# A change to a kernel

A Trainium2 kernel in Tile. Each change is traced through the code before it is run; then its result is given, and at the end why.

## The inputs

From the reference program:

~~~python
D_MODEL = 1024
BATCH = 1
SEQ = 512
DEPTH = 2
HEAD_DIM = 64
BLOCK = 128
A_GROUPS = ((128, 1), (512, 4), (2048, 16))
A_HEADS = 8
A_TOTAL_HEADS = len(A_GROUPS) * A_HEADS
B_Q_HEADS = 8
B_KV_HEADS = 2
B_WINDOW = 128
C_HEADS = 8
C_Q_RANK = 256
C_KV_RANK = 128
C_NOPE = 64
C_ROPE = 32
C_V = 64
ROPE_BASE = 10000.0
REL_BUCKETS = 32
REL_MAX_DIST = 2048
N_REL_HEADS = A_TOTAL_HEADS + B_Q_HEADS
N_BRANCH = 3
BRANCH_WIDTH = 512
D_FF = 2816
CONV_WIDTH = 3
ALPHA = (2 * DEPTH) ** 0.25
BETA = (8 * DEPTH) ** -0.25
LN_EPS = 1e-5
RMS_EPS = 1e-6
NEG = -1e30
A_QKV_COLS = len(A_GROUPS) * 3 * A_HEADS * HEAD_DIM
B_Q_COLS = B_Q_HEADS * HEAD_DIM
B_KV_COLS = 2 * B_KV_HEADS * HEAD_DIM
C_DQ_COLS = C_Q_RANK
C_DKV_COLS = C_KV_RANK + C_ROPE
GATE_COLS = N_BRANCH * D_MODEL
D_IN = IN_SPLITS[-1] + GATE_COLS
kernel_name = "hybrid_dilated_swa_mla_convglu_block"
_drawn_inputs = setup_inputs
def setup_inputs(seed: int = 0) -> dict:
    key = jax.random.key(seed)
    ks = jax.random.split(key, 20)
    f32 = jnp.float32
    nrm = lambda k, shape, scale: jax.random.normal(k, shape, f32) * scale
    return {
        'x': jax.random.normal(ks[0], (BATCH, SEQ, D_MODEL), f32),
        'rel_table': nrm(ks[1], (REL_BUCKETS, N_REL_HEADS), 0.2),
        'w_in': nrm(ks[2], (DEPTH, D_MODEL, D_IN), D_MODEL ** -0.5),
        'b_gate': nrm(ks[3], (DEPTH, GATE_COLS), 0.01),
        'sinks': nrm(ks[4], (DEPTH, B_Q_HEADS), 0.5),
        'q_norm_g': 1.0 + nrm(ks[5], (DEPTH, C_Q_RANK), 0.05),
        'kv_norm_g': 1.0 + nrm(ks[6], (DEPTH, C_KV_RANK), 0.05),
        'w_uq': nrm(ks[7], (DEPTH, C_Q_RANK, C_HEADS * (C_NOPE + C_ROPE)), C_Q_RANK ** -0.5),
        'w_ukv': nrm(ks[8], (DEPTH, C_KV_RANK, C_HEADS * (C_NOPE + C_V)), C_KV_RANK ** -0.5),
        'w_branch': nrm(ks[9], (DEPTH, N_BRANCH, BRANCH_WIDTH, D_MODEL), BRANCH_WIDTH ** -0.5 * BETA),
        'w_out': nrm(ks[10], (DEPTH, D_MODEL, D_MODEL), D_MODEL ** -0.5 * BETA),
        'ln1_g': 1.0 + nrm(ks[11], (DEPTH, D_MODEL), 0.05),
        'ln1_b': nrm(ks[12], (DEPTH, D_MODEL), 0.01),
        'w_ffn_up': nrm(ks[13], (DEPTH, D_MODEL, 2 * D_FF), D_MODEL ** -0.5),
        'conv_w': nrm(ks[14], (DEPTH, CONV_WIDTH, 2 * D_FF), CONV_WIDTH ** -0.5),
        'conv_b': nrm(ks[15], (DEPTH, 2 * D_FF), 0.01),
        'w_ffn_down': nrm(ks[16], (DEPTH, D_FF, D_MODEL), D_FF ** -0.5 * BETA),
        'ln2_g': 1.0 + nrm(ks[17], (DEPTH, D_MODEL), 0.05),
        'ln2_b': nrm(ks[18], (DEPTH, D_MODEL), 0.01),
    }
def setup_inputs(seed=0):
    import zlib
    import numpy as np
    out = dict(_drawn_inputs(seed))
    spreads = {}
    factors = {'rel_table': 8.0,
     'b_gate': 8.0,
     'sinks': 8.0,
     'q_norm_g': 8.0,
     'kv_norm_g': 8.0,
     'w_uq': 2.96,
     'ln1_b': 3.887,
     'conv_b': 8.0,
     'ln2_b': 4.029}
    for name, (base, spread) in spreads.items():
        noise = np.random.default_rng([zlib.crc32(name.encode()), seed]).standard_normal(out[name].shape)
        drawn = base * np.exp(spread * noise) if base else spread * noise
        out[name] = __import__('jax').numpy.asarray(drawn.astype(out[name].dtype))
    for name, factor in factors.items():
        out[name] = (out[name] * factor).astype(out[name].dtype)
    return out
~~~

## The kernel

This version passes the check below.

~~~python
import math
from collections import deque
from contextlib import ExitStack
import numpy as np
import concourse.bass as bass
import concourse.tile as tile
from concourse import mybir
from concourse._compat import with_exitstack
from concourse.masks import make_identity
F32 = mybir.dt.float32
F32R = mybir.dt.float32r
AF = mybir.ActivationFunctionType
ALU = mybir.AluOpType
AX = mybir.AxisListType
DVE = mybir.EngineType.DVE
P = 128
D = 1024
S = 512
KT = D // P
NT = S // P
DEPTH = 2
D_FF = 2816
ALPHA = (2 * DEPTH) ** 0.25
LN_EPS = 1e-5
RMS_EPS = 1e-6
NEG = -1e30
C_SCALE = 96.0 ** -0.5
UNIT = 24 * 0.218
SPAN = 3.5 * UNIT
COL_B = 4608
COL_BKV = COL_B + 512
COL_CQ = COL_BKV + 256
COL_CKV = COL_CQ + 256
COL_G = COL_CKV + 160
TABS = (384, 256, 256, 384)
def dap(base, offset, dims):
    return bass.AP(tensor=base.tensor, offset=base.offset + offset, ap=[list(d) for d in dims])
class Weights:
    AHEAD_LOAD, AHEAD_SPLIT = 4, 2
    def __init__(self, nc, raw_pool, pool, specs):
        self.nc, self.raw_pool, self.pool, self.specs = nc, raw_pool, pool, specs
        self.raw, self.parts = {}, {}
        self.loaded = self.split_to = self.used = 0
    def load(self, upto):
        while self.loaded < min(upto, len(self.specs)):
            raw = self.raw_pool.tile([P, 1024], F32, name="wraw", tag="raw")
            for dst, src in self.specs[self.loaded][2]:
                self.nc.sync.dma_start(dst(raw), src)
            self.raw[self.loaded] = raw
            self.loaded += 1
    def split(self, upto):
        nc = self.nc
        while self.split_to < min(upto, len(self.specs)):
            i = self.split_to
            self.load(i + 1)
            _, n, _, pool = self.specs[i]
            raw = self.raw.pop(i)
            tag = "w" if pool is None else "s"
            hi, lo = ((pool or self.pool).tile([P, 1024], F32R, name=nm, tag=tag) for nm in ("whi", "wlo"))
            nc.scalar.activation(hi[:, :n], raw[:, :n], AF.Copy)
            nc.vector.tensor_tensor(lo[:, :n], raw[:, :n], hi[:, :n].bitcast(F32), ALU.subtract)
            self.parts[i] = (hi, lo)
            self.split_to += 1
    def next(self, key, kts, n):
        i = self.used
        assert self.specs[i][0] == key and self.specs[i][1] == kts * n, (self.specs[i], key)
        self.used += 1
        self.split(i + 1)
        self.load(i + 1 + self.AHEAD_LOAD)
        self.split(i + 1 + self.AHEAD_SPLIT)
        return tuple(a[:, :kts * n].rearrange("p (k n) -> p k n", k=kts) for a in self.parts.pop(i))
class Attention:
    def __init__(self):
        self.queue, self.scored, self.turned = deque(), deque(), deque()
        self.budget = 0.0
        self.span, self.end = SPAN, None
    def step(self):
        more = bool(self.queue)
        if self.turned:
            self.turned.popleft().values()
        if len(self.scored) > (1 if more else 0):
            item = self.scored.popleft()
            item.turn()
            self.turned.append(item)
        if more:
            item = self.queue.popleft()
            item.scores()
            self.scored.append(item)
    def items(self):
        return (*self.queue, *self.scored, *self.turned)
    def left(self):
        return sum(i.cost for i in self.queue) + 0.5 * (len(self.scored) + len(self.turned))
    def gap(self, time):
        if self.end is not None:
            self.end -= time
            self.span = max(self.end, UNIT)
        self.budget = min(self.budget + time * self.left() / self.span, 4.0)
        while self.items() and self.budget > 0.0:
            self.budget -= self.queue[0].cost if self.queue else 0.5
            self.step()
    def drain(self, test=lambda item: True):
        while any(test(i) for i in self.items()):
            self.step()
@with_exitstack
def hybrid_trunk(ctx: ExitStack, tc: tile.TileContext, I, out):
    nc = tc.nc
    cp = ctx.enter_context(tc.tile_pool(name="cp", bufs=1))
    xp = ctx.enter_context(tc.tile_pool(name="xp", bufs=1))
    rawp = ctx.enter_context(tc.tile_pool(name="rawp", bufs=4))
    wp = ctx.enter_context(tc.tile_pool(name="wp", bufs=6))
    sp = ctx.enter_context(tc.tile_pool(name="sp", bufs=22))
    tp = ctx.enter_context(tc.tile_pool(name="tp", bufs=2))
    dp = ctx.enter_context(tc.tile_pool(name="dp", bufs=1, space=bass.MemoryType.DRAM))
    ps = ctx.enter_context(tc.tile_pool(name="ps", bufs=1, space=bass.MemoryType.PSUM))
    def bank(tag, bufs, name):
        return ps.tile([P, 512], F32, name=name, tag=tag, bufs=bufs)
    def mm_bank(name):
        return bank("mm", 3, name)
    def pt_bank(name):
        return bank("pt", 2, name)
    def s_bank(name):
        return bank("sc", 2, name)
    def o_bank(name):
        return bank("o", 1, name)
    def four_banks(name, c):
        if c:
            return [mm_bank(name) if t < 3 else o_bank(name) for t in range(NT)]
        return [s_bank(name) if t < 2 else pt_bank(name) for t in range(NT)]
    def slot(name, dtype=F32):
        return sp.tile([P, 1024], dtype, name=name, tag="s")
    def mm3(o, lh, ll, rh, rl, start, stop):
        nc.tensor.matmul(o, lh, rh, start=start, stop=False)
        nc.tensor.matmul(o, lh, rl, start=False, stop=False)
        nc.tensor.matmul(o, ll, rh, start=False, stop=stop)
    def split_to(hi, lo, src, scale=None):
        if scale is None:
            nc.scalar.activation(hi, src, AF.Copy)
            nc.vector.tensor_tensor(lo, src, hi.bitcast(F32), ALU.subtract)
        else:
            nc.scalar.activation(hi, src, AF.Copy, scale=scale)
            nc.vector.scalar_tensor_tensor(lo, src, scale, hi.bitcast(F32), op0=ALU.mult, op1=ALU.subtract)
    specs = []
    def col_chunk(key, w, row0, ncols_w, c0, n, k0=0, kts=KT, pool=None):
        src = dap(w, row0 * ncols_w + k0 * P * ncols_w + c0, [[ncols_w, P], [P * ncols_w, kts], [1, n]])
        specs.append((key, kts * n, [(lambda r: r[:, :kts * n].rearrange("p (k n) -> p k n", k=kts), src)], pool))
    D_IN = I["w_in"].shape[-1]
    N_UP = 2 * D_FF
    KF = D_FF // P
    HALVES = ((0, 11), (11, 22))
    MIXERS = (0, 1, 2)
    GATES = [(i, f) for i in MIXERS for f in range(KT)]
    GATE_LEAD = 2
    A_JOBS = [(0, 0), (0, 1), (0, 2), (1, 1), (1, 2), (1, 0)]
    def plan(l):
        w_in, r_in = I["w_in"], l * D
        def win(key, c0, n, k0=0, kts=KT, pool=None):
            col_chunk((l, key), w_in, r_in, D_IN, c0, n, k0=k0, kts=kts, pool=pool)
        for k in range(0, KT, 2):
            win(("lat", k), COL_CQ, 416, k, 2, sp if k < 6 else None)
        for j, (hf, g) in enumerate(A_JOBS):
            c0 = g * 1536 + hf * 256
            for k in (0, 4):
                win((j, "v", k), c0 + 1024, 256, k, 4)
            for c in range(2):
                for nm, o in (("q", 0), ("k", 512)):
                    win((j, nm, c), c0 + o + c * P, P)
        win("bk", COL_BKV, P)
        win("bv", COL_BKV + P, P)
        for i in range(4):
            pieces = []
            for kv in range(2):
                src = dap(w_in, r_in * D_IN + COL_B + kv * 256 + i * 64, [[D_IN, P], [P * D_IN, KT], [1, 64]])
                pieces.append((lambda r, o=kv * 64: r.rearrange("p (k n) -> p k n", k=KT)[:, :, o:o + 64], src))
            specs.append(((l, "bq", i), 1024, pieces, None))
        for n in range(len(GATES) + GATE_LEAD):
            if n < len(GATES):
                i, f = GATES[n]
                win(("g", i, f), COL_G + i * D + f * P, P)
            if n >= GATE_LEAD:
                i, f = GATES[n - GATE_LEAD]
                if f % 2 == 0:
                    if i != 1:
                        col_chunk((l, "br", i, f), I["w_branch"], (l * 3 + i) * 512, D, f * P, 256, kts=4)
                        continue
                    pieces = []
                    for h in range(2):
                        src = dap(I["w_branch"], ((l * 3 + i) * 512 + h * 256) * D + f * P,
                                  [[D, 64], [64 * D, 4], [1, 256]])
                        pieces.append((lambda r, o=h * 64: r[o:o + 64].rearrange("p (k n) -> p k n", k=4), src))
                    specs.append(((l, "br", i, f), 1024, pieces, None))
        for c in range(2):
            for k in range(0, KT, 2):
                col_chunk((l, "wo", c, k), I["w_out"], l * D, D, c * 512, 512, k0=k, kts=2, pool=sp if c else None)
        for h0, h1 in HALVES:
            for f in range(h0, h1):
                col_chunk((l, "ug", f), I["w_ffn_up"], l * D, N_UP, f * P, P)
                col_chunk((l, "uv", f), I["w_ffn_up"], l * D, N_UP, D_FF + f * P, P)
            for c in range(2):
                for k in range(h0, h1, 2):
                    col_chunk((l, "dn", c, k), I["w_ffn_down"], l * D_FF, D, c * 512, 512, k0=k,
                              kts=min(2, h1 - k), pool=sp if (h1, c) == (KF, 1) and k >= h1 - 3 else None)
    for l in range(DEPTH):
        plan(l)
    W = Weights(nc, rawp, wp, specs)
    ident = cp.tile([P, P], F32, name="ident")
    make_identity(nc, ident)
    mhalf = cp.tile([P, 2], F32, name="mhalf")
    nc.gpsimd.memset(mhalf, -0.5)
    xin = {}
    for t in range(NT):
        xin[t] = slot(f"xin{t}")
        nc.sync.dma_start(xin[t], I["x"][0, t * P:(t + 1) * P, :])
        if t == 0:
            W.load(4)
    rope_c = cp.tile([P, NT, 32], F32, name="rope_c")
    rope_s = cp.tile([P, NT, 32], F32, name="rope_s")
    nc.sync.dma_start(rope_c, I["rope_c"].rearrange("(t p) f -> p t f", p=P))
    nc.sync.dma_start(rope_s, I["rope_s"].rearrange("(t p) f -> p t f", p=P))
    cmask = cp.tile([P, 512], F32, name="cmask")
    nc.sync.dma_start(cmask, I["cmask"])
    tabs = []
    rel = cp.tile([33, 32], F32, name="rel")
    nc.vector.memset(rel, NEG)
    nc.sync.dma_start(rel[:32], I["rel_table"])
    hots = [slot("hot"), slot("hot")]
    nc.sync.dma_start(hots[0][:33, :896], I["onehot0"])
    nc.sync.dma_start(hots[1][:33, :384], I["onehot1"])
    def make_tables():
        for g, L in enumerate(TABS):
            c0 = sum(TABS[:g % 3])
            p = s_bank("pt_tab")
            nc.tensor.matmul(p[:8, :L], rel[:, g * 8:(g + 1) * 8], hots[g // 3][:33, c0:c0 + L], start=True, stop=True)
            ts_ = tp.tile([8, 384], F32, name="tab", tag="w2", bufs=4)
            nc.vector.tensor_copy(ts_[:, :L], p[:8, :L])
            td = dp.tile([8, L], F32, name=f"tabd{g}")
            nc.sync.dma_start(td, ts_[:, :L])
            rep = dp.tile([P, 8 * L], F32, name=f"rep{g}")
            nc.sync.dma_start(rep, dap(td, 0, [[0, P], [1, 8 * L]]))
            tabs.append(rep)
    def load_bias(g, starts):
        L = TABS[g]
        n = 256 if g in (0, 3) else P
        per = 4 // len(starts)
        b = slot("bias")
        v = b[:, :4 * n].rearrange("p (h k) -> p h k", h=4)
        for a, h0 in enumerate(starts):
            nc.sync.dma_start(v[:, a * per:(a + 1) * per],
                                dap(tabs[g], h0 * L + 127, [[8 * L - 1, P], [L, per], [1, n]]))
        return v
    def new_xT():
        return (xp.tile([P, KT, S], F32R, name="xh", tag="xh"), xp.tile([P, KT, S], F32R, name="xl", tag="xl"))
    def put_xT(xT, t, x_tok):
        late = []
        for half in range(2):
            p = pt_bank("xtp")
            for k in range(4):
                nc.tensor.transpose(p[:, k * P:(k + 1) * P], x_tok[:, (half * 4 + k) * P:(half * 4 + k + 1) * P], ident)
            pv = p.rearrange("p (k n) -> p k n", k=4)
            hi, lo = (a[:, half * 4:half * 4 + 4, t * P:(t + 1) * P] for a in xT)
            nc.scalar.activation(hi, pv, AF.Copy)
            late.append((lo, pv, hi))
        def finish():
            for lo, pv, hi in late:
                nc.vector.tensor_tensor(lo, pv, hi.bitcast(F32), ALU.subtract)
        return finish
    xT = new_xT()
    put_xT(xT, 0, xin.pop(0))()
    def o1(o, w, c0, xT, gap, cols=slice(0, S)):
        wh, wl = w
        for k in range(KT):
            mm3(o, wh[:, k, c0:c0 + P], wl[:, k, c0:c0 + P], xT[0][:, k, cols], xT[1][:, k, cols],
                k == 0, k == KT - 1)
            if k == KT // 2 - 1:
                gap(UNIT / 2)
    def rsqrt(r, v, eps):
        nc.gpsimd.tensor_scalar(r, v, eps, None, op0=ALU.add)
        nc.gpsimd.tensor_tensor(r, r, mhalf[:, :r.shape[-1]], ALU.pow)
    def ln_stats(y, st, c):
        nc.vector.bn_stats(st[:, c, :], y[:, c * 512:(c + 1) * 512])
    def ln(y, st, g_bc, b_bc):
        mv = tp.tile([P, 4], F32, name="mv", tag="mv", bufs=4)
        nc.vector.bn_aggr(mv[:, 0:2], st)
        rsqrt(mv[:, 3:4], mv[:, 1:2], LN_EPS)
        nc.vector.scalar_tensor_tensor(y, y, mv[:, 0:1], g_bc, op0=ALU.subtract, op1=ALU.mult)
        nc.vector.scalar_tensor_tensor(y, y, mv[:, 3:4], b_bc, op0=ALU.mult, op1=ALU.add)
    def new_stats(n):
        return [tp.tile([P, 2, 6], F32, name="st", tag="st", bufs=4) for _ in range(n)]
    def bcast(src, off, n, t):
        nc.sync.dma_start(t, dap(src, off, [[0, P], [1, n]]))
    x_dram = None
    for l in range(DEPTH):
        att = Attention()
        gap = att.gap
        vecs = cp.tile([P, 5, 44], F32, name="vecs", tag="vecs", bufs=2)
        bg2 = cp.tile([P, 24], F32, name="bg2", tag="bg2", bufs=2)
        vr = slot("vr")[:44, :640].rearrange("p (a b) -> p a b", a=5)
        nc.gpsimd.memset(vr, 0.0)
        nc.sync.dma_start(vr[:, 0:3, :], I["conv_w"][l].rearrange("w (t f) -> t w f", f=P))
        nc.sync.dma_start(vr[:, 3, :], I["conv_b"][l].rearrange("(t f) -> t f", f=P))
        nc.sync.dma_start(vr[:24, 4, :], I["b_gate"][l].rearrange("(t f) -> t f", f=P))
        def make_vectors():
            p = pt_bank("vecp")
            for i in range(5):
                nc.tensor.transpose(p[:, i * 44:(i + 1) * 44], vr[:, i, :], ident[:44, :44])
            nc.scalar.activation(vecs, p[:, :220].rearrange("p (a b) -> p a b", a=5), AF.Copy)
            nc.scalar.mul(bg2, vecs[:, 4, :24], 0.5)
        qg = cp.tile([P, 384], F32, name="qg", tag="qg")
        bcast(I["q_norm_g"], l * 256, 256, qg[:, :256])
        bcast(I["kv_norm_g"], l * 128, 128, qg[:, 256:])
        sink = cp.tile([P, 2, 8], F32, name="sink", tag="sink")
        bcast(I["sinks"], l * 8, 8, sink[:, 0])
        nc.vector.tensor_scalar(sink[:, 1], sink[:, 0], -1.0, None, op0=ALU.mult)
        wl = [W.next((l, ("lat", k)), 2, 416) for k in range(0, KT, 2)]
        latT = [sp.tile([P, 2, S], F32R, name="latT", tag="s") for _ in range(3)]
        kr = cp.tile([P, NT, 32], F32, name="kr", tag="kr")
        def rope(dst, src, t, heads):
            c = rope_c[:, t, None, :].to_broadcast([P, heads, 32])
            s_ = rope_s[:, t, None, :].to_broadcast([P, heads, 32])
            r = tp.tile([P, 2, 2, 32], F32, name="rp", tag="rp")[:, :, :heads, :]
            nc.vector.tensor_tensor(r[:, 0], src, c, ALU.mult)
            nc.vector.tensor_tensor(r[:, 1, :, :16], src[:, :, 16:], s_[:, :, :16], ALU.mult)
            nc.vector.tensor_tensor(r[:, 1, :, 16:], src[:, :, :16], s_[:, :, 16:], ALU.mult)
            nc.vector.tensor_tensor(dst, r[:, 0], r[:, 1], ALU.add)
        for t in range(NT):
            if t + 1 in xin:
                put_xT(xT, t + 1, xin.pop(t + 1))()
            p = mm_bank("latp")
            for k in range(KT):
                mm3(p[:, :416], xT[0][:, k, t * P:(t + 1) * P], xT[1][:, k, t * P:(t + 1) * P],
                    wl[k // 2][0][:, k % 2, :], wl[k // 2][1][:, k % 2, :], k == 0, k == KT - 1)
            sq = tp.tile([P, 384], F32, name="sq", tag="w2", bufs=4)
            rs = tp.tile([P, 6], F32, name="rs", tag="rs")
            nc.scalar.activation(sq[:, :256], p[:, :256], AF.Square, scale=1.0 / 16.0, accum_out=rs[:, 0:1])
            nc.scalar.activation(sq[:, 256:], p[:, 256:384], AF.Square, scale=128.0 ** -0.5, accum_out=rs[:, 1:2])
            rsqrt(rs[:, 4:6], rs[:, 0:2], RMS_EPS)
            nc.vector.scalar_tensor_tensor(sq[:, :256], p[:, :256], rs[:, 4:5], qg[:, :256], op0=ALU.mult, op1=ALU.mult)
            nc.vector.scalar_tensor_tensor(sq[:, 256:], p[:, 256:384], rs[:, 5:6], qg[:, 256:], op0=ALU.mult, op1=ALU.mult)
            rope(kr[:, t, None, :], p[:, None, 384:416], t, 1)
            q = s_bank("latq")
            for i in range(3):
                nc.tensor.transpose(q[:, i * P:(i + 1) * P], sq[:, i * P:(i + 1) * P], ident)
            for i in range(3):
                split_to(latT[i][:, 0, t * P:(t + 1) * P], latT[i][:, 1, t * P:(t + 1) * P], q[:, i * P:(i + 1) * P])
        o_dram = [dp.tile([S, 512], F32, name=f"o_dram{i}", tag=f"o_dram{i}") for i in range(3)]
        def load_oT(i):
            res = [(slot("oth", F32R).rearrange("p (k n) -> p k n", k=2),
                    slot("otl", F32R).rearrange("p (k n) -> p k n", k=2)) for _ in range(2)]
            for a in range(2):
                od = slot("od").rearrange("p (k n) -> p k n", k=2)
                if i:
                    nc.sync.dma_start(od, dap(o_dram[i], a * 2 * P * S, [[S, P], [P * S, 2], [1, S]]))
                    split_to(*res[a], od)
                    continue
                nc.sync.dma_start(od, dap(o_dram[i], a * 2 * P * 512, [[512, P], [P * 512, 2], [1, 512]]))
                for t in range(2):
                    p = pt_bank("otp")
                    for k in range(4):
                        nc.tensor.transpose(p[:, k * P:(k + 1) * P], od[:, t, k * P:(k + 1) * P], ident)
                    ts_ = slice((2 * a + t) * P, (2 * a + t + 1) * P)
                    for h in range(2):
                        split_to(res[h][0][:, :, ts_], res[h][1][:, :, ts_],
                                 p[:, h * 256:(h + 1) * 256].rearrange("p (k n) -> p k n", k=2))
            return res
        class Item:
            def __init__(self, job, t):
                self.job, self.t = job, t
                self.cost, self.mixer = job.cost(t), job.mixer
            def scores(self):
                j, t = self.job, self.t
                nk = len(j.keys(t))
                n = nk * P
                self.sb = tp.tile([P, 512], F32, name="sb", tag="sb", bufs=4) if nk <= 2 else slot("sb")
                self.st = j.stats(t, self)
                v = self.sb[:, :2 * n].rearrange("p (h k) -> p h k", h=2)
                k0 = j.keys(t)[0] * P
                if j.joint:
                    p = s_bank("scp")
                    pp = [p[:, h * n:(h + 1) * n] for h in range(2)]
                    mm3(p[:, :2 * n], *j.qk_joint(slice(t * P, (t + 1) * P), slice(k0, k0 + n)), True, True)
                else:
                    pp = [s_bank("scp")[:, :n] for _ in range(2)]
                    ops = [j.qk(h, slice(t * P, (t + 1) * P), slice(k0, k0 + n)) for h in range(2)]
                    for a, b, first, last in ((0, 2, True, False), (0, 3, False, False), (1, 2, False, True)):
                        for p, o in zip(pp, ops):
                            nc.tensor.matmul(p, o[a], o[b], start=first, stop=last)
                for h in range(2):
                    nc.vector.tensor_tensor_reduce(v[:, h, :], pp[h], j.bias(h, nk), -j.scale, j.floor(h),
                                                   ALU.add, ALU.min, self.st[:, h:h + 1])
                for h in range(2):
                    nc.scalar.activation(v[:, h, :], v[:, h, :], AF.Exp, bias=self.st[:, h:h + 1], scale=-1.0,
                                         accum_out=self.st[:, 2 + h:3 + h])
            def turn(self):
                nt = 2 * len(self.job.keys(self.t))
                self.job.normalize(self, nt // 2 * P)
                self.p = []
                for a0 in range(0, nt, 4):
                    m = min(4, nt - a0)
                    p = pt_bank("ptp")
                    for a in range(a0, a0 + m):
                        nc.tensor.transpose(p[:, (a - a0) * P:(a - a0 + 1) * P], self.sb[:, a * P:(a + 1) * P], ident)
                    q = slot("pT", F32R).rearrange("p (a n) -> p a n", a=2)
                    split_to(q[:, 0, :m * P], q[:, 1, :m * P], p[:, :m * P])
                    self.p.append(q)
            def values(self):
                j, t = self.job, self.t
                keys = j.keys(t)
                nk = len(keys)
                o = o_bank("op")
                for h in range(2):
                    for a, kt in enumerate(keys):
                        q, c = self.p[(h * nk + a) // 4], (h * nk + a) % 4 * P
                        (ph, pl), v = (q[:, i, c:c + P] for i in range(2)), j.vv[kt // j.vt][:, kt % j.vt, j.vh + h]
                        if j.direct:
                            mm3(o[:64, h * P:(h + 1) * P], v[:, 0], v[:, 1], ph, pl, a == 0, a == nk - 1)
                        else:
                            v = v.rearrange("p a d -> p (a d)")
                            nc.tensor.matmul(o[:, h * P:(h + 1) * P], ph, v, start=a == 0, stop=False)
                            nc.tensor.matmul(o[:, h * P:(h + 1) * P], pl, v, start=False, stop=a == nk - 1)
                if j.direct:
                    ot = tp.tile([P, 2, P], F32, name="ot", tag="ot", bufs=3)[:64]
                    nc.scalar.activation(ot, o[:64, :2 * P].rearrange("p (h n) -> p h n", h=2), AF.Copy)
                    nc.gpsimd.dma_start(dap(o_dram[j.mixer], j.c * P * S + t * P, [[S, 64], [64 * S, 2], [1, P]]), ot)
                else:
                    j.finish(t, self, o)
        def halves(h, q, k, qs, ks):
            b = slice(h * 64, h * 64 + 64)
            return q[b, 0, qs], q[b, 1, qs], k[b, 0, ks], k[b, 1, ks]
        def block_diagonal(src):
            parts = []
            for nm in ("kh", "kl"):
                a = slot(nm, F32R).rearrange("p (h n) -> p h n", h=2)
                nc.gpsimd.memset(a[64:, 0, :].bitcast(F32), 0.0)
                nc.gpsimd.memset(a[:64, 1, :].bitcast(F32), 0.0)
                parts.append(a)
            for h in range(2):
                b = slice(h * 64, h * 64 + 64)
                hi, lo = (a[b, h, :].rearrange("p (r i) -> p r i", r=4) for a in parts)
                split_to(hi, lo, src[b])
            return parts
        class JobA:
            scale, mixer, direct = 1.0, 0, False
            def __init__(self, hf, g, c, bv, vv):
                self.hf, self.g, self.c, self.bv, self.vv = hf, g, c, bv, vv
                self.joint = g > 0
                self.vt, self.vh = 2, 2 * c
            def normalize(self, item, n):
                pass
            def keys(self, t):
                return ([t - 1, t] if t else [t]) if self.g == 0 else [t]
            def cost(self, t):
                return 0.4 + 0.3 * len(self.keys(t))
            def stats(self, t, item):
                item.row = tp.tile([P, 132], F32, name="row", tag="row", bufs=4)
                return item.row[:, P:]
            def qk(self, h, qs, ks):
                return halves(h, self.q, self.k, qs, ks)
            def qk_joint(self, qs, ks):
                return self.q[:, 0, qs], self.q[:, 1, qs], self.k[0][:, :, ks], self.k[1][:, :, ks]
            def bias(self, h, nk):
                v = self.bv[:, 2 * self.c + h, :]
                return v if nk == 2 or self.g else v[:, P:]
            def floor(self, h):
                return 3.0e38
            def finish(self, t, item, o):
                nc.vector.tensor_reduce(item.row[:, :P].rearrange("p (h d) -> p h d", h=2),
                                        o[:, :2 * P].rearrange("p (h a d) -> p h d a", h=2, a=2), axis=AX.X, op=ALU.add)
                first, step = (t * P, 1) if self.g == 0 else (t, 4)
                nc.gpsimd.dma_start(dap(arow[self.hf], (self.g * S + first) * 264 + self.c * 132,
                                        [[step * 264, P], [1, 132]]), item.row)
        def project_a(l, j):
            hf, g = A_JOBS[j]
            vv = [slot("vv", F32R).rearrange("p (t h a d) -> p t h a d", t=2, h=4, a=2) for _ in range(2)]
            pv = [mm_bank("vp").rearrange("p (t c) -> p t c", t=2) for _ in range(2)]
            def tok(a, k, t):
                return a[:, k, t::4] if g else a[:, k, t * P:(t + 1) * P]
            w = [W.next((l, (j, "v", k)), 4, 256) for k in (0, 4)]
            for t in range(NT):
                for k in range(KT):
                    mm3(pv[t // 2][:, t % 2, :], tok(xT[0], k, t), tok(xT[1], k, t),
                        w[k // 4][0][:, k % 4, :], w[k // 4][1][:, k % 4, :], k == 0, k == KT - 1)
                if t % 2:
                    v = vv[t // 2].rearrange("p t h a d -> p (t h) a d")
                    split_to(v[:, :, 0, :], v[:, :, 1, :], pv[t // 2].rearrange("p t (h d) -> p (t h) d", h=4))
                gap(UNIT / 2)
            if not tabs:
                make_tables()
            if j == 0:
                make_vectors()
            bv = load_bias(g, (hf * 4,))
            for c in range(2):
                job = JobA(hf, g, c, bv, vv)
                for nm in ("q", "k"):
                    w = W.next((l, (j, nm, c)), KT, P)
                    p = mm_bank("qkp")
                    o1(p, w, 0, xT, gap)
                    if g and nm == "k":
                        job.k = block_diagonal(p.rearrange("p (i r) -> p r i", r=4))
                        gap(UNIT / 2)
                        continue
                    r = slot(nm, F32R).rearrange("p (a n) -> p a n", a=2)
                    setattr(job, nm, r)
                    src, dh, dl = p[:, :], r[:, 0, :], r[:, 1, :]
                    if g:
                        src = src.rearrange("p (i r) -> p r i", r=4)
                        dh, dl = (a.rearrange("p (r i) -> p r i", r=4) for a in (dh, dl))
                    split_to(dh, dl, src, 0.125 if nm == "q" else None)
                    gap(UNIT / 2)
                att.queue.extend(Item(job, t) for t in range(NT))
            if j % 3 == 2:
                att.queue.extend(Combine(hf, t) for t in range(NT))
        class JobB(JobA):
            g, mixer, joint, direct, vt, vh = 0, 1, False, True, NT, 0
            def __init__(self, i, bv, kv):
                self.i = self.c = i
                self.bv = bv
                self.k, self.vv = kv
            def stats(self, t, item):
                return tp.tile([P, 4], F32, name="bst", tag="bst", bufs=6)
            def bias(self, h, nk):
                v = self.bv[:, 2 * h + self.i % 2, :]
                return v if nk == 2 else v[:, P:]
            def floor(self, h):
                hd = 4 * h + self.i
                return sink[:, 1, hd:hd + 1]
            def normalize(self, item, n):
                st = item.st
                sm = tp.tile([P, 2], F32, name="sm", tag="sm")
                nc.vector.tensor_tensor(sm, sink[:, 0, self.i::4], st[:, 0:2], ALU.add)
                nc.scalar.activation(sm, sm, AF.Exp)
                nc.vector.tensor_tensor(st[:, 2:4], st[:, 2:4], sm, ALU.add)
                scale_rows(item, n)
            def project(self, l):
                p = mm_bank("qkp")
                o1(p, W.next((l, "bq", self.i), KT, P), 0, xT, gap)
                self.q = slot("q", F32R).rearrange("p (a n) -> p a n", a=2)
                split_to(self.q[:, 0, :], self.q[:, 1, :], p[:, :], 0.125)
                gap(UNIT / 2)
        def scale_rows(item, n):
            st = item.st
            nc.vector.reciprocal(st[:, 0:2], st[:, 2:4])
            for h in range(2):
                v = item.sb[:, h * n:(h + 1) * n]
                nc.vector.tensor_scalar(v, v, st[:, h:h + 1], None, op0=ALU.mult)
        def project_bkv(l):
            w = W.next((l, "bk"), KT, P)
            kk = slot("bk", F32R).rearrange("p (a n) -> p a n", a=2)
            vv = slot("bv", F32R).rearrange("p (t h a d) -> p t h a d", t=4, h=2, a=2)
            p = mm_bank("qkp")
            o1(p, w, 0, xT, gap)
            split_to(kk[:, 0, :], kk[:, 1, :], p[:, :])
            gap(UNIT / 2)
            p = mm_bank("vp")
            o1(p, W.next((l, "bv"), KT, P), 0, xT, gap)
            v_T = tp.tile([P, S], F32, name="v_T", tag="w2", bufs=4)
            nc.scalar.activation(v_T, p, AF.Copy)
            gap(UNIT / 2)
            p = pt_bank("vtp")
            for t in range(NT):
                nc.tensor.transpose(p[:, t * P:(t + 1) * P], v_T[:, t * P:(t + 1) * P], ident)
            v = vv.rearrange("p t h a d -> p (t h) a d")
            split_to(v[:, :, 0, :], v[:, :, 1, :], p.rearrange("p (t d) -> p t d", d=64))
            return kk, [vv]
        class JobC:
            scale, mixer, joint, direct, vt, vh = C_SCALE, 2, False, True, NT, 0
            def __init__(self, c):
                self.c = c
                self.q = {}
            def normalize(self, item, n):
                scale_rows(item, n)
            def keys(self, t):
                return list(range(t + 1))
            def cost(self, t):
                return 0.4 + 0.3 * len(self.keys(t))
            def stats(self, t, item):
                return tp.tile([P, 4], F32, name="bst", tag="bst", bufs=6)
            def qk(self, h, qs, ks):
                q = self.q[qs.start // P]
                return q[:96, 0, h, :], q[:96, 1, h, :], self.kh[:96, h, ks], self.kl[:96, h, ks]
            def bias(self, h, nk):
                return cmask[:, 512 - nk * P:]
            def floor(self, h):
                return 3.0e38
            def load(self, l):
                raw = tp.tile([P, 640], F32, name="craw", tag="cw", bufs=5)
                nc.sync.dma_start(raw[:, :384].rearrange("p (k n) -> p k n", k=2),
                                  dap(I["w_uq"], l * 256 * 768 + self.c * 192, [[768, P], [P * 768, 2], [1, 192]]))
                nc.sync.dma_start(raw[:, 384:640], dap(I["w_ukv"], l * 128 * 1024 + self.c * 256, [[1024, P], [1, 256]]))
                self.w = tuple(tp.tile([P, 640], F32R, name=n, tag="cw", bufs=5) for n in ("cwh", "cwl"))
                split_to(self.w[0][:, :640], self.w[1][:, :640], raw[:, :640])
        class ProjectC:
            cost, mixer = 0.6, 2
            def __init__(self, l, job, t):
                self.l, self.job, self.t = l, job, t
            def scores(self):
                j, t = self.job, self.t
                if t == 0:
                    j.kh, j.kl = (slot(n, F32R).rearrange("p (h n) -> p h n", h=2) for n in ("ckh", "ckl"))
                    j.vv = [slot("cv", F32R).rearrange("p (t h a d) -> p t h a d", t=4, h=2, a=2)]
                q = [a[:, :384].rearrange("p (k n) -> p k n", k=2) for a in j.w]
                u = [a[:, 384:640] for a in j.w]
                ts_ = slice(t * P, (t + 1) * P)
                p = mm_bank("cp")
                for k in range(2):
                    mm3(p[:, :192], latT[k][:, 0, ts_], latT[k][:, 1, ts_], q[0][:, k, :], q[1][:, k, :],
                        k == 0, k == 1)
                mm3(p[:, 192:448], latT[2][:, 0, ts_], latT[2][:, 1, ts_], u[0], u[1], True, True)
                self.qk = qk = tp.tile([P, 2, 2, 96], F32, name="cqk", tag="w2", bufs=4)
                pq = p[:, :192].rearrange("p (h f) -> p h f", h=2)
                pk = p[:, 192:448].rearrange("p (h f) -> p h f", h=2)
                nc.scalar.activation(qk[:, 0, :, :64], pq[:, :, :64], AF.Copy)
                nc.scalar.activation(qk[:, 1, :, :64], pk[:, :, :64], AF.Copy)
                rope(qk[:, 0, :, 64:], pq[:, :, 64:], t, 2)
                nc.gpsimd.tensor_copy(qk[:, 1, :, 64:], kr[:, t, None, :].to_broadcast([P, 2, 32]))
                split_to(j.vv[0][:, t, :, 0, :], j.vv[0][:, t, :, 1, :], pk[:, :, 64:])
            def turn(self):
                j, t = self.job, self.t
                ts_ = slice(t * P, (t + 1) * P)
                z = pt_bank("cz")
                for i in range(2):
                    for h in range(2):
                        nc.tensor.transpose(z[:96, (2 * i + h) * P:(2 * i + h + 1) * P], self.qk[:, i, h, :], ident)
                zv = z[:96].rearrange("p (h n) -> p h n", h=4)
                q = j.q[t] = tp.tile([P, 2, 2, P], F32R, name="cq", tag="cq", bufs=2)
                split_to(q[:96, 0], q[:96, 1], zv[:, 0:2])
                split_to(j.kh[:96, :, ts_], j.kl[:96, :, ts_], zv[:, 2:4])
            def values(self):
                if self.t == 1 and self.job.c < 3:
                    jobs_c[self.job.c + 1].load(self.l)
        arow = [dp.tile([3, S, 264], F32, name=f"arow{h}", tag=f"arow{h}") for h in range(2)]
        class Combine:
            cost, mixer = 0.6, 0
            def __init__(self, hf, t):
                self.hf, self.t = hf, t
            def scores(self):
                pass
            def turn(self):
                self.ct = sp.tile([P, 3, 264], F32, name="ct", tag="s")
                nc.sync.dma_start(self.ct, dap(arow[self.hf], self.t * P * 264, [[264, P], [S * 264, 3], [1, 264]]))
            def values(self):
                ct = self.ct.rearrange("p g (r n) -> p g r n", r=2)
                nm, lv = (ct[:, :, :, c:c + 2].rearrange("p g r h -> p (g r) h") for c in (P, P + 2))
                mx = tp.tile([P, 2, 4], F32, name="cmx", tag="cmx")
                def over_groups(z):
                    return z.rearrange("p (g a) h -> p a h g", g=3)
                def each_group(z):
                    return z.rearrange("p (a h) -> p a h", a=2)[:, None].to_broadcast([P, 3, 2, 2])
                w = tp.tile([P, 2, 6, 2], F32, name="cw_", tag="cw_")
                wg = w[:, 0].rearrange("p (g a) h -> p g a h", g=3)
                nc.vector.tensor_reduce(mx[:, 0].rearrange("p (a h) -> p a h", a=2), over_groups(nm), axis=AX.X, op=ALU.min)
                nc.vector.tensor_tensor(wg, each_group(mx[:, 0]), nm.rearrange("p (g a) h -> p g a h", g=3), ALU.subtract)
                nc.scalar.activation(w[:, 0], w[:, 0], AF.Exp)
                nc.vector.tensor_tensor(w[:, 1], w[:, 0], lv, ALU.mult)
                nc.vector.tensor_reduce(mx[:, 1].rearrange("p (a h) -> p a h", a=2), over_groups(w[:, 1]), axis=AX.X, op=ALU.add)
                nc.vector.reciprocal(mx[:, 0], mx[:, 1])
                nc.vector.tensor_tensor(wg, wg, each_group(mx[:, 0]), ALU.mult)
                ov = ct[:, :, :, :P].rearrange("p g r n -> p (g r) n").rearrange("p a (h d) -> p a h d", h=2)
                nc.vector.tensor_tensor(ov, ov, w[:, 0][:, :, :, None].to_broadcast([P, 6, 2, 64]), ALU.mult)
                ot = tp.tile([P, 256], F32, name="ot", tag="ot", bufs=3)
                o2 = ot.rearrange("p (r n) -> p r n", r=2)
                nc.vector.tensor_tensor(o2, ct[:, 0, :, :P], ct[:, 1, :, :P], ALU.add)
                nc.vector.tensor_tensor(o2, o2, ct[:, 2, :, :P], ALU.add)
                nc.gpsimd.dma_start(o_dram[0][self.t * P:(self.t + 1) * P, self.hf * 256:(self.hf + 1) * 256], ot)
        jobs_c = [JobC(c) for c in range(4)]
        for j in range(len(A_JOBS)):
            project_a(l, j)
        kv = project_bkv(l)
        for i in range(4):
            if i % 2 == 0:
                bv = load_bias(3, (i, 4 + i))
            job = JobB(i, bv, kv)
            job.project(l)
            att.queue.extend(Item(job, t) for t in range(NT))
        jobs_c[0].load(l)
        for job in jobs_c:
            pc, items = ([cls(*a, job, t) for t in range(NT)] for cls, a in ((ProjectC, (l,)), (Item, ())))
            att.queue.extend((pc[0], pc[1], items[0], pc[2], items[1], pc[3], items[2], items[3]))
        att.end = 20 * UNIT
        mg = [slot(f"mg{a}").rearrange("p (f n) -> p f n", f=2) for a in range(4)]
        mhl, oT, gs = [], {}, {}
        for n in range(len(GATES) + GATE_LEAD):
            if n < len(GATES):
                i, f = GATES[n]
                pg = mm_bank("gp")
                o1(pg, W.next((l, ("g", i, f)), KT, P), 0, xT, gap)
                gs[n] = tp.tile([P, S], F32, name="gs", tag="w2", bufs=4)
                nc.scalar.activation(gs[n], pg, AF.Tanh, bias=bg2[:, i * KT + f:i * KT + f + 1], scale=0.5)
                gap(UNIT / 2)
                if f == GATE_LEAD - 1:
                    att.drain(lambda item: item.mixer == i)
                    oT[i] = load_oT(i)
            if n < GATE_LEAD:
                continue
            n -= GATE_LEAD
            i, f = GATES[n]
            if f % 2 == 0:
                wb = W.next((l, "br", i, f), 4, 256)
            pb = mm_bank("bp")
            b0 = (f % 2) * P
            for k in range(4):
                hi, lo = (a[:, k % 2, :] for a in oT[i][k // 2])
                mm3(pb, wb[0][:, k, b0:b0 + P], wb[1][:, k, b0:b0 + P], hi, lo, k == 0, k == 3)
            acc, g = mg[f // 2][:, f % 2, :], gs.pop(n)
            if i == MIXERS[0]:
                nc.vector.scalar_tensor_tensor(acc, g, 1.0, pb, op0=ALU.add, op1=ALU.mult)
            else:
                nc.vector.scalar_tensor_tensor(g, g, 1.0, pb, op0=ALU.add, op1=ALU.mult)
                nc.vector.tensor_tensor(acc, acc, g, ALU.add)
            if i == MIXERS[2]:
                if f % 2 == 0:
                    mhl.append([slot(nm, F32R).rearrange("p (f n) -> p f n", f=2) for nm in ("mh", "ml")])
                split_to(mhl[f // 2][0][:, f % 2, :], mhl[f // 2][1][:, f % 2, :], acc, 0.5)
            gap(UNIT / 2)
        gb = [slot("lng"), slot("lnb")]
        bcast(I["ln1_g"], l * D, D, gb[0])
        bcast(I["ln1_b"], l * D, D, gb[1])
        xT = new_xT()
        x1, st = [], new_stats(NT)
        for t in range(NT):
            x1.append(slot("x1"))
            nc.sync.dma_start(x1[t], I["x"][0, t * P:(t + 1) * P, :] if l == 0 else x_dram[t * P:(t + 1) * P, :])
        def out_proj(p, t, w, k):
            for kk in range(2):
                hi, lo = (a[:, kk, t * P:(t + 1) * P] for a in mhl[k // 2])
                mm3(p, hi, lo, w[0][:, kk, :], w[1][:, kk, :], k + kk == 0, k + kk == KT - 1)
        def residual(t, c, p):
            cs = slice(c * 512, (c + 1) * 512)
            nc.vector.scalar_tensor_tensor(x1[t][:, cs], x1[t][:, cs], ALPHA, p, op0=ALU.mult, op1=ALU.add)
            ln_stats(x1[t], st[t], c)
        pp = four_banks("wop", 0)
        for k in range(0, KT, 2):
            w = W.next((l, "wo", 0, k), 2, 512)
            for t in range(NT):
                out_proj(pp[t], t, w, k)
        for t in range(NT):
            residual(t, 0, pp[t])
        ws = [W.next((l, "wo", 1, k), 2, 512) for k in range(0, KT, 2)]
        pp = four_banks("wop", 1)
        with tc.manual_schedule(engines={DVE}):
            late = None
            for t in range(NT):
                for w, k in zip(ws, range(0, KT, 2)):
                    out_proj(pp[t], t, w, k)
                residual(t, 1, pp[t])
                if late and t < NT - 1:
                    late()
                ln(x1[t], st[t], *gb)
                if t == NT - 1:
                    late()
                late = put_xT(xT, t, x1[t])
            late()
        gb = [slot("lng"), slot("lnb")]
        bcast(I["ln2_g"], l * D, D, gb[0])
        bcast(I["ln2_b"], l * D, D, gb[1])
        def conv(p, ft, name):
            c = tp.tile([P, S], F32, name=name, tag="w2", bufs=4)
            w = [vecs[:, i, ft:ft + 1] for i in range(4)]
            nc.scalar.activation(c, p, AF.Identity, scale=w[2], bias=w[3])
            nc.vector.scalar_tensor_tensor(c[:, 1:], p[:, :S - 1], w[1], c[:, 1:], op0=ALU.mult, op1=ALU.add)
            nc.vector.scalar_tensor_tensor(c[:, 2:], p[:, :S - 2], w[0], c[:, 2:], op0=ALU.mult, op1=ALU.add)
            return c
        if l + 1 < DEPTH:
            x_dram = dp.tile([S, D], F32, name="x_dram")
        for hi_, (h0, h1) in enumerate(HALVES):
            hT = {}
            def glu(f, cg, cv):
                nc.scalar.activation(cg, cg, AF.Silu)
                nc.vector.tensor_tensor(cv, cv, cg, ALU.mult)
                hT[f] = sp.tile([P, 2, S], F32R, name="hT", tag="s")
                split_to(hT[f][:, 0, :], hT[f][:, 1, :], cv)
            def pair(f):
                return (("ug", f), ("uv", KF + f))
            start = h0
            if h0 == 0:
                start = 2
                us = [(W.next((l, key, f), KT, P), s_bank("up") if i < 2 else mm_bank("up"), ft)
                      for i, (f, (key, ft)) in enumerate((f, z) for f in range(2) for z in pair(f))]
                for cols in (slice(0, 256), slice(256, 512)):
                    for w, p, _ in us:
                        o1(p[:, cols], w, 0, xT, gap, cols=cols)
                cs = [conv(p, ft, "cgv") for _, p, ft in us]
                for f in range(2):
                    glu(f, *cs[2 * f:2 * f + 2])
            for f in range(start, h1):
                cs = []
                for key, ft in pair(f):
                    w, p = W.next((l, key, f), KT, P), mm_bank("up")
                    o1(p, w, 0, xT, gap)
                    cs.append(conv(p, ft, "cgv"))
                glu(f, *cs)
            def down(p, t, w, k):
                for kk in range(k, min(k + 2, h1)):
                    h = hT[kk]
                    mm3(p, h[:, 0, t * P:(t + 1) * P], h[:, 1, t * P:(t + 1) * P], w[0][:, kk - k, :], w[1][:, kk - k, :],
                        kk == h0, kk == h1 - 1)
            for c in range(2):
                pp = four_banks("dnp", c)
                cs = slice(c * 512, (c + 1) * 512)
                ks = list(range(h0, h1, 2))
                tail = h0 > 0 and c == 1
                for k in ks[:-4] if tail else ks:
                    w = W.next((l, "dn", c, k), min(2, h1 - k), 512)
                    for t in range(NT):
                        down(pp[t], t, w, k)
                if h0 == 0:
                    for t in range(NT):
                        nc.vector.scalar_tensor_tensor(x1[t][:, cs], x1[t][:, cs], ALPHA, pp[t],
                                                       op0=ALU.mult, op1=ALU.add)
                elif c == 0:
                    st = new_stats(NT)
                    for t in range(NT):
                        nc.vector.tensor_tensor(x1[t][:, cs], x1[t][:, cs], pp[t], ALU.add)
                        ln_stats(x1[t], st[t], 0)
                else:
                    ws = [(W.next((l, "dn", c, k), min(2, h1 - k), 512), k) for k in ks[-4:]]
                    more = l + 1 < DEPTH
                    if more:
                        xT = new_xT()
                    with tc.manual_schedule(engines={DVE}):
                        late = None
                        for t in range(NT):
                            for w, k in ws:
                                down(pp[t], t, w, k)
                            nc.vector.tensor_tensor(x1[t][:, cs], x1[t][:, cs], pp[t], ALU.add)
                            ln_stats(x1[t], st[t], 1)
                            if late:
                                late()
                            ln(x1[t], st[t], *gb)
                            rows = (x_dram if more else out[0])[t * P:(t + 1) * P, :]
                            (nc.gpsimd if more else nc.sync).dma_start(rows, x1[t])
                            late = put_xT(xT, t, x1[t]) if more else None
                        if late:
                            late()
    assert W.used == len(specs)
_INS = ['x', 'rel_table', 'w_in', 'b_gate', 'sinks', 'q_norm_g', 'kv_norm_g', 'w_uq', 'w_ukv', 'w_branch', 'w_out',
        'ln1_g', 'ln1_b', 'w_ffn_up', 'conv_w', 'conv_b', 'w_ffn_down', 'ln2_g', 'ln2_b']
def _bucket(n):
    n = np.maximum(n, 0)
    scaled = np.log(np.maximum(n, 1).astype(np.float32) / 16) / math.log(2048 / 16)
    large = 16 + (scaled * 16).astype(np.int32)
    return np.where(n < 16, n, np.minimum(large, 31))
def _constants():
    c, hots = {}, []
    for g, L in enumerate(TABS):
        i = np.arange(L)
        near, top, mult, every = ((255, 128, 1, 1), (127, 127, 4, 1), (127, 127, 4, 4), (255, 127, 1, 1))[g]
        n = near - i
        valid = (n >= 0) & (n <= top) & (n % every == 0)
        oh = np.zeros((33, L), np.float32)
        oh[_bucket(n * mult)[valid], i[valid]] = 1.0
        oh[32, ~valid] = 1.0
        hots.append(oh)
    c["onehot0"] = np.concatenate(hots[:3], 1)
    c["onehot1"] = hots[3]
    pos = np.arange(S, dtype=np.float32)
    inv = np.float32(10000.0) ** (-np.arange(0, 32, 2, dtype=np.float32) / np.float32(32))
    ang = pos[:, None] * inv[None, :]
    cos, sin = np.cos(ang), np.sin(ang)
    c["rope_c"] = np.concatenate([cos, cos], 1).astype(np.float32)
    c["rope_s"] = np.concatenate([-sin, sin], 1).astype(np.float32)
    m = np.zeros((P, 512), np.float32)
    m[:, 384:] = np.where(np.arange(P)[None, :] <= np.arange(P)[:, None], 0.0, NEG)
    c["cmask"] = m
    return c
def kernel(**inputs):
    import concourse.bacc as _bacc
    from concourse.bass_utils import run_bass_kernel_spmd as _run
    nc = _bacc.Bacc("TRN2", target_bir_lowering=False, num_devices=1)
    arrays, args = {}, {}
    for name, a in list((n, inputs[n]) for n in _INS) + list(_constants().items()):
        a = np.ascontiguousarray(a)
        arrays[f"in_{name}_dram"] = a
        args[name] = nc.dram_tensor(f"in_{name}_dram", a.shape, mybir.dt.from_np(a.dtype), kind="ExternalInput").ap()
    o = nc.dram_tensor("out_0_dram", (1, S, D), F32, kind="ExternalOutput").ap()
    with tile.TileContext(nc, schedule_with_timeline_sim=True) as tc:
        hybrid_trunk(tc, args, o)
    r = _run(nc, [arrays], core_ids=[0])
    return r.results[0]["out_0_dram"]
~~~

## The check

Each version is built for the chip and then run in the instruction-level simulator with its race detector on. The run must end, and the outputs must be finite and agree with the reference within bounds. A version can fail by a data race, a semaphore race, a deadlock, NaN or inf, wrong values, a read of memory that it has not written, or a refusal by the build. The simulator fills memory that was never written with NaN and refuses most reads of bytes that still belong to an earlier tile. Tile gives a tile its slot at its first write; tiles of one tag take their slots in the order in which the code first writes them, while other ready work may be reordered; a deadlock over slots is found when the kernel is built. The race detector takes semaphore waits and drains, with what follows from them, as order. Queue order serves between TensorE's matmuls and transposes, except in the row-tile case below; on another engine it does not order a compute instruction's write after an earlier compute instruction's read, whatever the distance. It also counts as data races, when nothing orders them, two engines on one PSUM bank and 32-partition quadrant, reads included; two matmuls from different row tiles of one tiling mode into one bank and quadrant; and two Pool instructions in which different Q7 cores both read or both write the same 16 partitions, the cores being counted from each operand's start partition. A wait on an engine's compute instruction covers its earlier compute instructions. Most reads of SBUF or PSUM bytes last written under another tensor's name are refused, padding included.

## Change 1, to the kernel above

~~~diff
--- before.py
+++ after.py
@@ -156,7 +156,7 @@
         def win(key, c0, n, k0=0, kts=KT, pool=None):
             col_chunk((l, key), w_in, r_in, D_IN, c0, n, k0=k0, kts=kts, pool=pool)
         for k in range(0, KT, 2):
-            win(("lat", k), COL_CQ, 416, k, 2, sp if k < 6 else None)
+            win(("lat", k), COL_CQ, 416, k, 2, sp if k < (4 if l else 8) else None)
         for j, (hf, g) in enumerate(A_JOBS):
             c0 = g * 1536 + hf * 256
             for k in (0, 4):
~~~

### Trace

1. One hunk, in `plan`: the pool of the four `("lat", k)` weight specs, k = 0, 2, 4, 6. Before: k = 0, 2, 4 in `sp` (tag "s", bufs 22), k = 6 in `wp` (tag "w", bufs 6). After: layer 0 has all four in `sp`; layer 1 has k = 0, 2 in `sp` and k = 4, 6 in `wp`. Shapes (`[P, 1024]` F32R), sources, PSUM banks and pool sizes stay.

2. Operands. `Weights.split` picks `(pool or self.pool)` and `tag = "w" if pool is None else "s"`. Both pools are SBUF, and `hi[:, :n]`, `lo[:, :n]` with n = 832 are written by the `activation` and the `tensor_tensor` before `next` returns them. No unwritten bytes are read. Only slot counts and first-write order can matter.

3. Look-ahead. `next` for index i calls `split(i + 1 + 2)`. The four calls `wl = [W.next((l, ("lat", k)), 2, 416) ...]` use local indices 0..3, so specs up to 5 are split before the `t` loop. Specs 4 and 5 are `(0, "v", 0)` and `(0, "v", 4)`, pool None, four "w" tiles.

4. Layer 0, tag "w": only specs 4, 5 are there, four tiles of six. Pressure falls from six to four.

5. Layer 0, tag "s". Can 22 slots hold it? Written before the `t` loop: `xin` 4, `hots` 2, `vr` 1, lat halves 8, total 15. In the loop `latT` adds 3, total 18 even with no `xin` released. `hots` and `vr` stay until `make_tables` and `make_vectors`. The lat halves are released after the matmuls of t = 3, which need none of the later "s" tiles. `vv` (2) brings at most 20. The count fits, two above the old one and below 22.

6. Layer 1, tag "s": lat halves fall from 6 to 4 tiles. Fewer slots are asked for there.

7. Layer 1, tag "w", in write order. The tail of layer 0 has h0 = 11, h1 = 22, `ks` = 11, 13, 15, 17, 19, 21. For c = 1, `k >= h1 - 3` sends 19 and 21 to `sp`; `ws` over `ks[-4:]` holds 15 and 17 in "w". `next` for k = 19 splits lat0 of layer 1, for k = 21 lat2, both in `sp`. The tail of layer 0 therefore adds no new "w" tile, and dn15, dn17 are released when their matmuls end.

8. Layer 1 start. `next(lat0)` splits index 2, lat4: "w" tiles 1, 2. `next(lat2)` splits lat6: tiles 3, 4. `next(lat4)` splits v0: tiles 5, 6. `next(lat6)` splits v4: tiles 7, 8. All six slots are then taken by lat4, lat6, v0. Tile 7 needs a release: lat4 and lat6 are read by `mm3(p[:, :416], ...)` for t = 0..3 and freed after t = 3; v0 is freed only in `project_a`. In the old code the set was lat6, v0, v4, exactly six.

9. Is the wait of v4 a cycle? v4's `whi` waits for the lat matmuls of t = 3. Those need `xT` (written in layer 0's tail), the `wl` tiles, all written earlier than v4, and a bank from `mm_bank("latp")`, three slots. t = 0, 1, 2 take three banks; t = 3 needs the bank of t = 0 released. Its readers are the two `AF.Square` activations, the two `scalar_tensor_tensor` and `rope`. They write `sq` (tag "w2"), `rs`, `rp`, `kr`, none of tag "w".

10. The `AF.Square` of t = 0 runs on ScalarE and is written after v4's `activation(hi...)`. If that queue kept code order, the chain would close: v4 waits on t = 3, t = 3 on bank t = 0, bank t = 0 on `Square`, `Square` behind v4. But the slot is given at first write, and tiles of one tag keep their write order; other ready work may pass. `tc.manual_schedule(engines={DVE})` covers only the two LayerNorm tails, and this split lies outside both. So `Square` and the VectorE readers may go ahead of the waiting split, and the chain stays open.

11. Remaining dependants. v4's raw tile stays in "raw" (bufs 4) longer; `load` prefetches up to index 7 behind it, and those loads feed only later specs. The `sync` DMAs of `vr`, `qg`, `sink` are written before the `wl` line. `latT` is tag "s" and is written by `split_to` after `q`, independent of "w". Once t = 3's matmuls end, lat4 frees two slots, v4 is split, and `project_a` starts. Reuse of a slot is ordered by Tile's release of the earlier tile.

12. Weighing. Layer 0 fits in "s" with margin. The riskiest new access is v4's write into "w" in layer 1, the seventh and eighth live request on six slots; it is freed by the last `mm3(p[:, :416], ...)` at t = 3, which depends on no later "w" tile. A build-time deadlock remains possible if ScalarE kept code order there. The forecast is a pass, with a later start of the v4 split.

Verdict before the run: it passes the check (chance of passing: 77 in 100).

### Result

The version passed the check.

## Why change 1 passed

A near version deadlocked:

~~~text
DeadlockException: Deadlock detected!
Tile whi_159 (needed by I-161, InstActivation from kernel.py::60) is waiting for a slot of tag 'w' of pool 'wp' (bufs=6); all of that tag's slots are held by whi_143, whi_149, whi_153, wlo_144, wlo_150, wlo_154.
Tile qg_9847 (needed by I-9848, InstDMACopy from kernel.py::289) is waiting for a slot of tag 'qg' (without tag= or offset=, a tile's tag is its name) of pool 'cp' (bufs=1); all of that tag's slots are held by qg_137.
Tile sink_9850 (needed by I-9851, InstDMACopy from kernel.py::289) is waiting for a slot of tag 'sink' (without tag= or offset=, a tile's tag is its name) of pool 'cp' (bufs=1); all of that tag's slots are held by sink_140.
[cut]
~~~

From that version to this one:

~~~diff
--- before.py
+++ after.py
@@ -157,5 +157,5 @@
             col_chunk((l, key), w_in, r_in, D_IN, c0, n, k0=k0, kts=kts, pool=pool)
         for k in range(0, KT, 2):
-            win(("lat", k), COL_CQ, 416, k, 2, sp if k < (4 if l else 0) else None)
+            win(("lat", k), COL_CQ, 416, k, 2, sp if k < (4 if l else 8) else None)
         for j, (hf, g) in enumerate(A_JOBS):
             c0 = g * 1536 + hf * 256
~~~

The deciding rule comes from the code and the message: a tag deadlocks when its slots are all held by tiles that cannot be released until a waiting tile is written.

The weak place is tag "w" (`bufs=6`). The `t` loop needs all four lat chunks at once, eight tiles. With `(4 if l else 0)` layer 0 puts all eight in "w": lat0, lat2, lat4 fill the six slots, matching the three `whi`/`wlo` pairs in the message, and `whi_159`, the seventh "w" tile in write order and so lat6's `whi`, waits. Each chunk is last read at t = 3, while t = 0 cannot finish without `wl[3]`. `mm_bank("latp")` has three slots, so t = 3 never gets a bank and nothing is freed. The `qg` and `sink` waits (`bufs=1`), likely layer 1's, follow from that stall.

`(4 if l else 8)` sends layer 0's eight tiles to `sp`; tag "s" then counts at most 20 of 22 up to the first two `vv` tiles. In layer 1, the same in both versions, only lat4 and lat6 take "w": four slots, with v0 in the last two. v4 waits, but the `t` loop does not read it, and `mm3(p[:, :416], ...)` at t = 3 frees lat4. The original kept only lat6 in "w". A chip run: not run.

The trace in hindsight. Steps 8 to 10 decided it: in layer 1 the tile that waits for "w" is v4, which the lat loop does not read, so t = 3 completes and frees two slots. Step 5's counts hold: 15, 18, 20 against 22. The result settles the doubt of steps 10 and 12: the build found no cycle through ScalarE, so the `AF.Square` work was placed ahead of the waiting split. Step 10 rested on the scheduler's stated freedom to reorder ready work, not on a printed line.

To carry over. When weight tiles move between pool tags, count the tiles of each tag that one loop needs live together against `bufs`, per layer and with the look-ahead included. A request beyond `bufs` is safe only if the last readers of enough holders to free the slots it needs do not depend on the waiting tile.
